# A change to a kernel

A Trainium2 kernel in Tile. Each change is traced through the code before it is run; then its result is given, and at the end why.

## The inputs

From the reference program:

~~~python
D_MODEL = 1024
BATCH = 1
SEQ = 1024
DEPTH = 1
DEC_BATCH = 8
DEC_SEQ = 1
PAST_LEN = 512
PAGE_SIZE = 128
D_MIX = D_MODEL
HEAD_DIM = 64
D_NSA = D_MIX // 2
N_HEADS = D_NSA // HEAD_DIM
N_KV = 2
GROUP = N_HEADS // N_KV
D_KV = 2 * N_KV * HEAD_DIM
CMP_BLOCK = 64
N_SELECT = 16
WINDOW = 512
Q_BLOCK = 64
D_POOL = D_MIX // 4
POOL_WINDOWS = (2, 4, 8, 16)
N_POOL_GROUPS = 4
POOL_GROUP_DIM = D_POOL // N_POOL_GROUPS
POOL_MAX = 16
D_GMLP = D_MIX - D_NSA - D_POOL
N_GMLP_GROUPS = 4
GMLP_GROUP_DIM = D_GMLP // N_GMLP_GROUPS
CHUNK = 128
D_IN = 2 * D_NSA + 3 * D_KV + 3 * N_HEADS + 2 * D_POOL + 3 * D_GMLP
EPS = 1e-6
NEG_INF = -1e30
SEL_FORCED = 1e4
SEL_INVALID = -1e4
kernel_name = 'hymba_nsa_pool_gmlp_step'
_first_inputs = setup_inputs
_narrow_inputs = setup_inputs
~~~

The reference program's inputs, by name, type and shape:

~~~text
x_prompt: float32 [1, 1024, 1024]
x_sample: float32 [8, 1, 1024]
cache_kv_cmp: float32 [1, 40, 128, 2, 2, 64]
cache_kv_sel: float32 [1, 40, 128, 2, 2, 64]
cache_kv_win: float32 [1, 8, 512, 2, 2, 64]
state_pool: float32 [1, 8, 15, 256]
page_table: int32 [8, 4]
norm_pre: float32 [1, 1024]
w_in: float32 [1, 1024, 3096]
cmp_pe: float32 [1, 2, 64, 64]
cmp_w1: float32 [1, 2, 64, 64]
cmp_w2: float32 [1, 2, 64, 64]
pool_w: float32 [1, 4, 64, 64]
pool_scale: float32 [1, 256]
gmlp_norm: float32 [1, 256]
gmlp_ws: float32 [1, 4, 128, 128]
gmlp_bs: float32 [1, 4, 128]
w_out: float32 [1, 1024, 1024]
norm_post: float32 [1, 1024]
~~~

## The kernel

This version passes the check below. Parts that the changes do not touch are left out, as marked.

~~~python
# ... lines 1 to 4 stand in the diff
from concourse import mybir
from concourse._compat import with_exitstack
F32 = mybir.dt.float32
F16 = mybir.dt.float16
I32 = mybir.dt.int32
AF = mybir.ActivationFunctionType
ALU = mybir.AluOpType
AX = mybir.AxisListType
NT = 1032
# ... lines 14 to 17 left out
(G_KSK, G_KWK, G_KSV, G_KWV, G_Q, G_KCK, G_KCV, G_ZC0, G_U0, G_ZC1, G_U1,
# ... lines 19 to 28 left out
    return o
NCT = _lay(CT, [("ts", 1024), ("tw", 640)])
NCP = _lay(CP, [("tc", 128), ("mc", 128), ("sl", 8), ("bm", 8),
                ("cnt", 32), ("qsc", 4)])
# ... lines 33 to 39 stand in the diff
    nc = tc.nc
    V, S, G, Y = nc.vector, nc.scalar, nc.gpsimd, nc.sync
    PS = bass.MemoryType.PSUM
    fp = ctx.enter_context(tc.tile_pool(name="fp", bufs=2, space=PS))
    sp = ctx.enter_context(tc.tile_pool(name="sp", bufs=2, space=PS))
    op = ctx.enter_context(tc.tile_pool(name="op", bufs=2, space=PS))
    C = tc.alloc_tile_pool(name="C", bufs=1, side="left")
    W = tc.alloc_tile_pool(name="W", bufs=1, side="left")
    X = tc.alloc_tile_pool(name="X", bufs=1, side="left")
    RW = tc.alloc_tile_pool(name="RW", bufs=1, side="right")
    D = tc.alloc_tile_pool(name="D", bufs=1, side="right")
# ... lines 51 to 55 left out
    hold = {}
    def bg_step():
        for g in list(bg):
            try:
                next(g)
            except StopIteration:
                bg.remove(g)
    def run_post(p):
# ... lines 64 to 69 stand in the diff
                bg.remove(r)
    def flush():
        while posts:
            run_post(posts.pop(0))
    def need(*keys):
        n = 0
        while any(k not in hold for k in keys):
            flush()
# ... lines 78 to 83 stand in the diff
    def settle():
        n = 0
        flush()
        while bg:
            bg_step()
            flush()
            n += 1
            assert n < 60
    def chunk(gen):
        r = next(gen, None)
        if r is None:
            return None
# ... lines 96 to 101 stand in the diff
            pass
    cpt = C.tile([128, NCP], F32, name="cpt")
    ctt = C.tile([128, NCT], F32, name="ctt")
    cdt = C.tile([128, NCD], F32, name="cdt")
    bstt = C.tile([128, 256], F32, name="bstt")
    gnb = D.tile([128, 256], F32, name="gnb")
    wst = C.tile([128, 2, 512], F16, name="wst")
    qa = C.tile([128, 8, 8, 128], F16, name="qa")
    ka = [C.tile([128, 2, 1024], F16, name=f"ka{b}") for b in range(2)]
    kl = [C.tile([128, NT], F16, name=f"kl{b}") for b in range(2)]
    vn = [C.tile([128, 18, 128], F16, name=f"vn{b}") for b in range(2)]
    mxg = C.tile([128, 2, 2, NT], F16, name="mxg")
    vnh = C.tile([128, 2, 8, 256], F16, tag="mxp", name="vnh")
    pct = C.tile([128, 16, 128], F16, name="pct")
    vbd = C.tile([128, 2, 512], F16, name="vbd")
    invg = C.tile([128, 8, 8, 3], F32, name="invg")
    rst = C.tile([128, 8], F32, name="rst")
# ... lines 119 to 128 stand in the diff
    one1 = C.tile([128, 128], F32, name="one1")
    oda = C.tile([128, 64], F32, name="oda")
    psc2 = C.tile([128, 2], F32, name="psc2")
    R = X.tile([128, NT], F32, name="R")
# ... lines 133 to 138 stand in the diff
    mp = D.tile([128, 2, 16], F32, name="mp")
    qd32 = D.tile([128, 4, 8], F32, name="qd32")
    qd = D.tile([128, 2, 8, 8], F16, name="qd")
    ptt = D.tile([1, 32], I32, name="ptt")
# ... lines 143 to 147 left out
    def ccd(name):
        o, n = CD[name]
        return cdt[:, o:o + n]
    def cce(name):
# ... lines 152 to 158 stand in the diff
    w2k = swl[:, :, 256:512]
    w2v = swl[:, :, 512:576]
    w2b = [swl[:, :, 576:704], swl[:, :, 704:832]]
# ... lines 162 to 168 stand in the diff
            Y.dma_start(rg, A["wvg"][:, :, 128:152])
            raw = (raw, rg)
        else:
            Y.dma_start(raw, A["wt"][gi])
        raws[gi] = raw
    def split_w(gi):
        raw = raws.pop(gi)
        if gi == "vg":
            ws = D.tile([128, 2, 8, 152], F16, tag="vs", name="wsvg", bufs=1)
            parts = ((raw[0], 0, 128), (raw[1], 128, 152))
        else:
            ws = X.tile([128, 2, 8, 128], F16, tag="ws", name=f"ws{gi}", bufs=2)
            parts = ((raw, 0, 128),)
# ... lines 182 to 187 stand in the diff
                V.scalar_tensor_tensor(ws[:, 1, :, a:b], r, 64.0, ws[:, 0, :, a:b], ALU.mult, ALU.subtract)
        wsp[gi] = ws
    def hilo(hi, lo, src):
        S.activation(hi, src, AF.Copy)
        V.tensor_tensor(lo, src, hi, ALU.subtract)
    xraw = {}
    def load_x(k):
        xraw[k] = t32(f"xr{k}")
        Y.dma_start(xraw[k], A["xT"][k])
# ... lines 197 to 201 left out
    def sq_x(k):
        x = xraw.pop(k)
        if k == 0:
            S.activation(acc, x, AF.Square)
        else:
            S.activation(x, x, AF.Square)
            (V if k > 5 else G).tensor_tensor(acc, acc, x, ALU.add)
    pgv = {}
    def page(b, j):
        n = b * 4 + j
        if n not in pgv:
            pgv[n] = Y.value_load(ptt[0:1, n:n + 1], min_val=0, max_val=39)
        return bass.ds(pgv[n], 1)
    draw = {}
    def load_cmp(b):
        t = D.tile([128, 2, 512], F32, tag="draw", name=f"cr{b}", bufs=2)
        for j in range(4):
            Y.dma_start(t[:, :, j * 128:(j + 1) * 128],
                        A["ccmp"][page(b, j)].rearrange("o p (r c) -> (o p) r c", r=2))
        draw["c", b] = t
    def load_kv(kv, b):
        t = D.tile([128, 2, 512], F32, tag="draw", name=f"{kv}r{b}", bufs=2)
        for j in range(4):
            Y.dma_start(t[:, 0, j * 128:(j + 1) * 128],
                        A["csel" + kv][page(b, j)].rearrange("o p c -> (o p) c"))
        Y.dma_start(t[:, 1], A["cwin" + kv][b])
        draw[kv, b] = t
    dloads = [("c", b) for b in range(8)] + [("k", b) for b in range(8)] + [("v", b) for b in range(8)]
    def nxt_load():
        if dloads:
            kind, b = dloads.pop(0)
# ... lines 233 to 236 left out
    def dhl(name):
        return D.tile([128, 2, 1024], F16, tag="dhl", name=name, bufs=2)
    def small_w():
        for o, n, dst in ((0, 832, swl), (832, 256, wpl)):
            r = D.tile([128, n], F32, tag="draw", name=f"swr{o}", bufs=2)
            Y.dma_start(r, A["sw"][:, o:o + n])
            S.activation(dst[:, 0], r, AF.Copy, scale=64.0)
            V.scalar_tensor_tensor(dst[:, 1], r, 64.0, dst[:, 0], ALU.mult, ALU.subtract)
        r2 = D.tile([128, 4, 128], F32, tag="draw", name="swr2", bufs=2)
        Y.dma_start(r2, A["sw"][:, 1088:1600].rearrange("p (g i) -> p g i", g=4))
# ... lines 247 to 250 left out
    S.dma_start(cdt, A["cd"])
    acc = t32("acc")
    load_w(G_KSK)
    load_x(0)
    load_w(G_KWK)
# ... lines 256 to 261 stand in the diff
    split_w(G_KWK)
    pa = [sp.tile([128, 1024], F32, tag="s", name=f"pa{i}") for i in range(2)]
    pf = [fp.tile([128, 512], F32, tag="f", name=f"pf{i}") for i in range(2)]
    def t_mms(ps, ws, c, k, st, en):
# ... lines 266 to 271 left out
    ws0, ws1 = wsp[G_KSK], wsp[G_KWK]
    for k in range(8):
# ... lines 274 to 284 left out
        if k == 5:
            Y.dma_start(cet, A["ce"])
# ... lines 287 to 290 left out
    Y.dma_start(cpt, A["cp"])
    Y.dma_start(ptt, A["pt"])
    Y.dma_start(pett, A["cx"][:, 0:128])
    nxt_load()
    nxt_load()
    Y.dma_start(gnb, A["cx"][:, 128:384])
    Y.dma_start(bstt, A["cx"][:, 384:640])
    ws2 = wsp[G_KSV]
    p2 = op.tile([128, 512], F32, tag="o", name="p2")
    pq = op.tile([128, 512], F32, tag="o", name="pq")
    for k in range(4):
        t_mms(p2[:, :CH], ws2, 0, k, k == 0, False)
    for i in range(8):
        mm(pq[:, i:i + 1], acc[:, i * 128:i * 128 + 128], one1[:, 0:1], True, True)
    mm(pq[0:8, 8:9], acc[:, 1024:NT], one1[:, 0:1], True, True)
    ssd = D.tile([8, 1], F32, name="ssd")
    rsd = D.tile([8, 1], F32, name="rsd")
    V.tensor_scalar(ssq, pq[:, 0:8], 1.0 / 1024, EPS, ALU.mult, ALU.add)
    G.tensor_tensor(rst, ssq, nhalf[:, 0:8], ALU.pow)
    V.tensor_scalar(ssd, pq[0:8, 8:9], 1.0 / 1024, EPS, ALU.mult, ALU.add)
    G.tensor_tensor(rsd, ssd, nhalf[0:8, 0:1], ALU.pow)
    dg = t32("dg", [128, 8, 128])
# ... lines 313 to 316 left out
    for k in range(4, 8):
        t_mms(p2[:, :CH], ws2, 0, k, False, k == 7)
    for q, (a, b, l, r) in enumerate(((0, 512, one1, dg[:, 0:4]), (512, 1024, one1, dg[:, 4:8]),
                                      (1024, NT, one1[0:8], dgd))):
# ... lines 321 to 330 left out
    def post_k(b, t):
        G.dma_start(A[("o_ks", "o_kw")[b]][0], t)
        kh = t32(f"kh{b}", [128, NT], F16)
        S.activation(kh, t, AF.Copy)
        V.tensor_tensor(kl[b], t, kh, ALU.subtract)
        for d in range(2):
            for k in range(2):
                G.dma_start(ka[b][d * 64:d * 64 + 64, k], kh[k * 64:k * 64 + 64, 0:1024])
        V.tensor_copy(knw[b][:, 0], kh[:, 1024:NT])
        V.tensor_copy(knw[b][:, 1], kl[b][:, 1024:NT])
    def post_v(b, t):
        G.dma_start(A[("o_ks", "o_kw")[b]][1], t)
        vh = D.tile([128, 2, 1152], F16, tag="vs", name=f"vh{b}", bufs=1)
        G.memset(vh[:, :, NT:1152], 0.0)
        hilo(vh[:, 0, :NT], vh[:, 1, :NT], t)
        Y.dma_start_transpose(out=vn[b], in_=vh.rearrange("p a c -> p (a c)"))
    def post_q(g, t):
# ... lines 348 to 351 left out
        V.tensor_copy(qd32[:, g], t[:, 1024:NT])
# ... lines 353 to 355 left out
    for gg, b in ((g0, 0), (g1, 1)):
        t = t32(f"tk{b}")
# ... lines 358 to 364 left out
    nx2 = {a: b for a, b in zip(order, order[2:])}
    def prefetch(gi):
        if gi in nxt:
            split_w(nxt[gi])
# ... lines 369 to 374 stand in the diff
        for c in range(3):
            if c == 0 and pre is not None:
                evac(t, pre, c, scale)
                continue
            ps = fp.tile([128, 512], F32, tag="f", name=f"ps{gi}_{c}")[:, :CH]
# ... lines 380 to 386 left out
    def compress(jobs, nm, fin):
        ps = sp.tile([128, 1024], F32, tag="s", name=f"cps{nm}")
# ... lines 389 to 393 left out
        def done():
            th = D.tile([128, 1024], F32, tag="th", name=f"th{nm}", bufs=1)
# ... lines 396 to 402 left out
    def add_pe(b):
        x = draw["c", b]
        for r in range(2):
            xv = x[:, r].rearrange("p (n c) -> p n c", c=64)
            G.tensor_tensor(xv, xv, pet[:, r].unsqueeze(1).to_broadcast([128, 8, 64]), ALU.add)
    def prep(kind, b):
        x = draw.pop((kind, b))
# ... lines 410 to 413 left out
    def dec_cmp():
# ... lines 415 to 418 left out
        for b in range(8):
# ... lines 420 to 423 left out
            hl = chl.pop(("c", b))
            yield compress([(r, hl, r * 512, ms[:, r, b * 8:b * 8 + 8]) for r in range(2)], f"d{b}", f"cd{b}")
    kchl = {}
    def post_kc(r, t):
        G.dma_start(A["o_kc"][r], t)
        x = t32(f"xk{r}", [128, 1024])
        V.tensor_tensor(x.rearrange("p (n c) -> p n c", c=64), t[:, 0:1024].rearrange("p (n c) -> p n c", c=64),
                        pet[:, r].unsqueeze(1).to_broadcast([128, 16, 64]), ALU.add)
        hl = t32(f"kch{r}", [128, 2, 1024], F16)
        hilo(hl[:, 0], hl[:, 1], x)
        kchl[r] = hl
    def prompt_cmp():
# ... lines 436 to 461 left out
        def done():
# ... lines 463 to 470 left out
            vb = t32("vb", [128, 8, 64])
            V.tensor_tensor(vb, vc.unsqueeze(1).to_broadcast([128, 8, 64]),
                            ccp("bm").unsqueeze(2).to_broadcast([128, 8, 64]), ALU.mult)
            hilo(vbd[:, 0], vbd[:, 1], vb.rearrange("p s d -> p (s d)"))
            hold["kvc"] = 1
# ... lines 476 to 481 stand in the diff
            for s in range(8):
                o = ps[:, t4 * 128 + s * 16:t4 * 128 + s * 16 + 16]
                mm(o, qa[:, i, s], kca[:, 0, s % 2], True, False)
                mm(o, qa[:, i, s], kca[:, 1, s % 2], False, True)
        def done():
            B4 = [128, 4, 8, 16]
            t = t32(f"ct{bt}", B4)
            tab = ccp("tc").rearrange("p (i n) -> p i n", n=16)[:, bt * 4:bt * 4 + 4]
            mk = ccp("mc").rearrange("p (i n) -> p i n", n=16)[:, bt * 4:bt * 4 + 4]
            tf = t.rearrange("p i s n -> p (i s) n")
            m = W.tile([128, 32], F32, tag="cm", name=f"cm{bt}", bufs=1)
            m3 = m.rearrange("p (i s) -> p i s", s=8)
# ... lines 494 to 499 stand in the diff
            V.tensor_tensor(t, t, ccp("sl").unsqueeze(1).unsqueeze(3).to_broadcast(B4), ALU.mult)
            S.activation(tq, tq, AF.Exp)
            yield
# ... lines 503 to 508 left out
            hl = t32(f"chl{bt}", [128, 2, 512], F16)
            tt = t.rearrange("p i s n -> p (i s n)")
            S.activation(hl[:, 0], tt, AF.Copy)
            yield
# ... lines 513 to 518 stand in the diff
        for k in range(2):
            a = k * 64
            src = qd32[a:a + 64].rearrange("p g b -> p b g")
            V.tensor_copy(qd[a:a + 64, 0, :, k * 4:k * 4 + 4], src)
# ... lines 523 to 525 left out
    def dec_gates():
        xdr = D.tile([128, 2, 8, 64], F16, tag="th", name="xdr", bufs=1)
        for h, xx in ((0, xh), (1, xl)):
            for k in range(8):
                V.tensor_copy(xdr[:, h, k].rearrange("p (b h) -> p b h", h=8),
                              xx[k][:, 1024:NT].unsqueeze(2).to_broadcast([128, 8, 8]))
# ... lines 532 to 538 left out
        def done():
# ... lines 540 to 543 left out
            V.tensor_tensor(rr, R[0:64, 1024:NT], cce("oneh")[0:64], ALU.mult)
# ... lines 545 to 556 left out
    def dec_k():
        st = sp.tile([128, 2, 8, 4, 16], F32, tag="s", name="st")
        for b in range(8):
# ... lines 560 to 563 left out
            hl = chl.pop(("k", b))
# ... lines 565 to 569 left out
            def done(b=b):
                both = D.tile([128, 2, 4, 16, 8], F32, tag="th", name="stl", bufs=1)
# ... lines 572 to 579 left out
    def dec_soft():
# ... lines 581 to 618 left out
        def done_b():
            pd = D.tile([128, 640], F32, tag="th", name="pd", bufs=1)
# ... lines 621 to 633 left out
            Y.dma_start_transpose(out=ptd, in_=ph.rearrange("p h c -> p (h c)"))
# ... lines 635 to 641 left out
        def done_c():
# ... lines 643 to 653 left out
            Y.dma_start_transpose(out=pcd, in_=pch.rearrange("p h c -> p (h c)"))
            hold["pcd"] = pcd
        yield 0.15, done_c
    def dec_v():
# ... lines 658 to 660 left out
        for b in range(8):
            if b < 7:
                prep("v", b + 1)
            hl = chl.pop(("v", b))
            if b == 0:
# ... lines 666 to 669 left out
                p2 = pcd[:, 0]
                mm(od[:, 0], vcd[:, 0], p2, False, False)
                mm(od[:, 0], vcd[0:64, 1], p2[0:64], False, False)
# ... lines 673 to 690 left out
    def d_mms(ps, ws, c0):
        for k in range(8):
            w0, w1 = ws[:, 0, k, c0:c0 + 128], ws[:, 1, k, c0:c0 + 128]
            mm(ps, w0, xh[k][:, 1024:NT], k == 0, False)
            mm(ps, w0, xl[k][:, 1024:NT], False, False)
            mm(ps, w1, xh[k][:, 1024:NT], False, k == 7)
    yza_t = {}
    def vgroup():
        big = C.tile([128, 2, 8, 256], F32, tag="yza", name="vbig")
# ... lines 700 to 714 left out
        def done_d(ps=ps):
            V.scalar_tensor_tensor(vnd, ps[:, 0:16].rearrange("p (f b) -> p f b", f=2), 1.0 / 64,
                                   R[:, 1024:NT].unsqueeze(1).to_broadcast([128, 2, 8]), ALU.mult, ALU.mult)
            sqd = D.tile([128, 16], F32, name="sqd")
            vf = vnd.rearrange("p f b -> p (f b)")
            V.tensor_tensor(sqd, vf, vf, ALU.mult)
            hold["sqd"] = sqd
        yield 1.3, done_d
        yield 0, None
        ps = op.tile([128, 512], F32, tag="o", name="vsps")
        sqd = hold["sqd"]
        mm(ps[:, 0:16], cce("bones"), sqd, True, True)
# ... lines 727 to 733 stand in the diff
            for f in range(2):
                V.tensor_scalar(vnd[:, f], vnd[:, f], ccd("gn")[:, f:f + 1], None, ALU.mult)
            G.dma_start(A["o_gvs"], vnd)
        yield 0.1, done_s
# ... lines 738 to 752 left out
    def vnorm():
        big = yza_t.pop("v")
# ... lines 755 to 757 left out
        ss = D.tile([128, 8, 4], F32, name="vss")
        V.tensor_reduce(ss, sq.rearrange("p t (g c) -> p (t g) c", c=64), AX.X, ALU.add)
        r2 = D.tile([128, 8], F32, name="vr2")
        V.tensor_tensor(r2, rst, rst, ALU.mult)
# ... lines 762 to 768 stand in the diff
        v4 = v32.rearrange("p t (g c) -> p (t g) c", c=64)
        V.tensor_tensor(v4, v4, ssf.unsqueeze(2).to_broadcast([128, 32, 64]), ALU.mult)
        yield
        V.tensor_tensor(v32, v32, gnb.unsqueeze(1).to_broadcast([128, 8, 256]), ALU.mult)
# ... lines 773 to 775 left out
        G.dma_start(A["o_gv"], v32[:, 7])
        hold["vn"] = 1
    def zagroup(c):
        prefetch(G_ZA + c)
        if c == 0:
            need("vn")
            yza_t["z"] = C.tile([128, 8, 512], F32, tag="yza", name="yza")
# ... lines 783 to 797 left out
        yield from half(1)
        ps = fp.tile([128, 512], F32, tag="f", name=f"zdps{c}")
        d_mms(ps[:, 0:8], ws, 0)
        def done_d():
            zt = C.tile([128, 2, 8], F32, tag="zt", name=f"zt{c}", bufs=2)
            V.scalar_tensor_tensor(zt[:, 0], ps[:, 0:8], 1.0 / 64, R[:, 1024:NT], ALU.mult, ALU.mult)
# ... lines 804 to 808 left out
        yield from half(0)
    def dec_mix():
# ... lines 811 to 814 left out
            V.tensor_tensor(t[a:a + 64], oda[a:a + 64].rearrange("p (b k g) -> p k g b", k=2, g=4)[:, k],
                            yzd[a:a + 64], ALU.mult)
        V.tensor_scalar(t, t, 2.0 ** -11, None, ALU.mult)
        hilo(md[:, 0], md[:, 1], t)
# ... lines 819 to 829 stand in the diff
    def post_u(f2):
        def f(t):
# ... lines 832 to 850 stand in the diff
            for n4 in range(4):
                n = h * 4 + n4
                for g2 in range(2):
                    g = f2 * 2 + g2
# ... lines 855 to 867 left out
    def post_pin(f2):
        def f(t):
            while "mxg0" not in hold or "mxg1" not in hold:
                yield
            if "mx" not in hold:
                hold["mx"] = C.tile([128, 2, 2, NT], F16, tag="mxp", name="mxp")
            hl = hold["mx"][:, f2]
            dsh = W.tile([128, 8, 16], F32, tag="dsh", name=f"dsh{f2}", bufs=1)
# ... lines 876 to 881 stand in the diff
                    G.memset(ab[:, :, 0:16], 0.0)
                    G.tensor_copy(a[:, 16:17], t[:, 0:1])
                    G.tensor_tensor(a[:, 17:528], t[:, 1:512], t[:, 0:511], ALU.add)
                else:
                    G.tensor_tensor(a[:, 2:528], t[:, 498:1024], t[:, 497:1023], ALU.add)
                if f2 == 0:
                    G.tensor_tensor(b[64:128, 16:528], a[64:128, 16:528], a[64:128, 14:526], ALU.add)
                else:
                    l4, l8 = (16, 16) if h == 0 else (4, 8)
# ... lines 891 to 899 stand in the diff
                    r = slice(k * 64, k * 64 + 64)
                    w = (2, 4, 8, 16)[f2 * 2 + k]
                    src = (a, b)[k]
# ... lines 903 to 910 left out
                if h == 1:
                    dd = W.tile([128, 2, 8], F32, tag="sd", name=f"sd{f2}", bufs=1)
                    V.tensor_copy(dsh[:, :, 15], t[:, 1024:NT])
                    G.dma_start(A["o_ps"][f2], dsh[:, :, 1:16])
                    for k in range(2):
                        r = slice(k * 64, k * 64 + 64)
                        w = (2, 4, 8, 16)[f2 * 2 + k]
                        V.tensor_reduce(dd[r, 0], dsh[r, :, 16 - w:16], AX.X, ALU.add)
                        V.scalar_tensor_tensor(dd[r, 1], dd[r, 0], 1.0 / w, t[r, 1024:NT], ALU.mult, ALU.subtract)
# ... lines 920 to 927 stand in the diff
        yield from wait(f"dh{f2}", f"zb{f2}")
        mxp = hold["mx"]
        hl = mxp[:, f2]
        y = hold.pop(f"zb{f2}")
        w = wpl[:, :, f2 * 128:f2 * 128 + 128]
# ... lines 933 to 939 stand in the diff
            c0 = c * CH
            mm(ps, w[:, 0], hl[:, 0, c0:c0 + CH], True, False)
            mm(ps, w[:, 0], hl[:, 1, c0:c0 + CH], False, False)
# ... lines 943 to 950 left out
    def weave(main, side, per):
        owed = 0.0
        while True:
# ... lines 954 to 957 left out
            owed += c
            while side and owed >= per:
                owed -= per
                if chunk(side[0]) is None:
                    side.pop(0)
# ... lines 963 to 967 left out
    weave(tgroup(G_KSV, 1.0 / 64, lambda t: post_v(0, t), pre=p2[:, :CH]), side, PARAM["p0"])
    weave(tgroup(G_KWV, 1.0 / 64, lambda t: post_v(1, t)), side, PARAM["p0"])
    weave(vgroup(), side, PARAM["p0"])
    side.append(dec_gates())
    for g in range(4):
        weave(group_q(g), side, PARAM["p1"])
    flush()
    dec_q()
    side += [dec_k(), dec_soft()]
    weave(tgroup(G_KCK, 1.0 / 64, lambda t: post_kc(0, t)), side, PARAM["p2"])
    weave(tgroup(G_KCV, 1.0 / 64, lambda t: post_kc(1, t)), side, PARAM["p2"])
    side += [prompt_cmp(), dec_v()]
    Y.dma_start(ctt, A["ct"])
    for c in range(4):
        weave(zagroup(c), side, PARAM["p3"])
    while side:
        drain(side.pop(0))
    settle()
# ... lines 986 to 991 stand in the diff
        return (0, i + 1, 0), (1, n, i + 1)
    def qk(u):
        i, s0, nh = u
        nt = i + 1 + min(i + 1, 5)
        P = AT.tile([128, nh, nt * 128], F32, tag="P", name=f"P{i}_{s0}", bufs=2)
        sm = AT.tile([128, nh, 4], F32, tag="sm", name=f"sm{i}_{s0}", bufs=4)
        for h in range(nh):
# ... lines 999 to 1025 left out
    def norm_a(u, P, sm):
        i, s0, nh = u
        nt = i + 1 + min(i + 1, 5)
        V.scalar_tensor_tensor(sm[:, :, 2:4], sm[:, :, 2:4], 1e-30, invg[:, i, s0:s0 + nh, 1:3], ALU.max, ALU.mult)
        V.reciprocal(sm[:, :, 2:4], sm[:, :, 2:4])
        H = AT.tile([128, 2, nh, nt * 128], F16, tag="H", name=f"H{i}_{s0}", bufs=2)
        for h in range(nh):
# ... lines 1033 to 1036 left out
    def norm_b(u, P, sm, H):
        i, s0, nh = u
        nt = i + 1 + min(i + 1, 5)
        for h in range(nh):
# ... lines 1041 to 1044 left out
        pt = AT.tile([128, 2 * nh * nt, 128], F16, tag="T", name=f"T{i}_{s0}", bufs=3)
        Y.dma_start_transpose(out=pt, in_=H.rearrange("p a h c -> p (a h c)"))
        return pt
    obank = {}
    def pv(u, pt):
        i, s0, nh = u
# ... lines 1051 to 1054 left out
        for h in range(nh):
# ... lines 1056 to 1059 left out
            for br, n, off in spans(i):
                for j in range(n):
# ... lines 1062 to 1065 left out
                    mm(o[:, 0:64], pt[:, nh * nt + q], vn[br][:, kt, c], False, False)
        if (s0 + nh) % 4 == 0:
# ... lines 1068 to 1074 left out
    def combine(i, h):
        ob = obank.pop((i, h)).rearrange("p (s h d) -> p s h d", h=2, d=64)
        c = slice(h * 256, h * 256 + 256)
        t = AT.tile([128, 4, 64], F32, tag="mt", name=f"mt{i}_{h}", bufs=1)
# ... lines 1079 to 1082 left out
        if h == 0:
            hold["mh"] = AT.tile([128, 2, 512], F16, tag="mh", name=f"mh{i}", bufs=1)
# ... lines 1085 to 1088 left out
        if h == 1:
            Y.dma_start_transpose(out=qa[:, i], in_=hl.rearrange("p a c -> p (a c)"))
            hold[f"ma{i}"] = qa[:, i]
    wo = {}
    forder = (6, 7, 5, 4, 0, 1, 2, 3)
    def open_out():
        X.release()
        outp["O"] = tc.alloc_tile_pool(name="O", bufs=1, side="left", reuse_waits="tile")
        outp["gpb"] = outp["O"].tile([128, 1024], F32, name="gpb")
# ... lines 1098 to 1129 stand in the diff
                yield
                for x in forder[q - 1:q + 1]:
                    wo[x] = outp[x]
    def mixl(f, hl, i):
# ... lines 1134 to 1136 left out
        return t[:, (f - 4) % 2, hl, i * 128:i * 128 + 128]
    def outproj(i):
        O = outp["O"]
        xr = O.tile([128, 1024], F32, tag="xr", name=f"xr{i}", bufs=1)
# ... lines 1141 to 1146 stand in the diff
            G.tensor_scalar(sq[:, 2:3], sq[:, 2:3], 1.0 / 1024, 4096 * EPS, ALU.mult, ALU.add)
            G.tensor_tensor(sq[:, 3:4], sq[:, 2:3], nhalf[:, 0:1], ALU.pow)
# ... lines 1149 to 1154 stand in the diff
            for q, f in enumerate(forder):
                while f not in wo:
                    yield 0, None
                yield from wait(("mxg0", "mxg1", "mxp1", "mxp0")[q] if q < 4 else f"ma{i}")
                mm(ps, mixl(f, 0, i), wo[f][:, 0, c], q == 0, False)
                mm(ps, mixl(f, 0, i), wo[f][:, 1, c], False, False)
                mm(ps, mixl(f, 1, i), wo[f][:, 0, c], False, q == 7)
                if q < 7 and (q == 3 or len(wo) < 8):
# ... lines 1163 to 1169 stand in the diff
                if n == 1:
                    return fin()
            yield 2.6, done
    def dec_out():
        O = outp["O"]
        yield from wait("mxp0", "mxp1", "mxg0", "mxg1")
        while len(wo) < 8:
            yield 0, None
        ps = fp.tile([128, 512], F32, tag="f", name="dops")
        for dt in range(8):
            o = ps[:, dt * 8:dt * 8 + 8]
            for f in range(8):
                if f < 4:
                    r = md[:, 0, f], md[:, 1, f]
                else:
                    t = hold["mx"] if f < 6 else mxg
                    r = t[:, (f - 4) % 2, 0, 1024:NT], t[:, (f - 4) % 2, 1, 1024:NT]
                w = wo[f][:, :, dt * 128:dt * 128 + 128]
# ... lines 1188 to 1192 left out
        o32 = O.tile([128, 8, 8], F32, name="do32")
        both = W.tile([128, 2, 64], F32, tag="dsh", name="dsq", bufs=1)
        sq = both[:, 0]
        xsd = both[:, 1].rearrange("p (a b) -> p a b", a=8)
        Y.dma_start(xsd, A["xTs"])
        def done():
            S.activation(sq, ps[:, 0:64], AF.Square)
            V.tensor_copy(o32.rearrange("p a b -> p (a b)"), ps[:, 0:64])
            hold["dsq"] = 1
        yield 2.6, done
        yield from wait("dsq")
        ps2 = fp.tile([128, 512], F32, tag="f", name="dops2")
        mm(ps2[:, 0:64], one1, sq, True, True)
        def fin():
# ... lines 1207 to 1209 left out
            G.tensor_tensor(r, r, nhalf[:, 0:8], ALU.pow)
            yield
            V.tensor_tensor(o32, o32, r.unsqueeze(1).to_broadcast([128, 8, 8]), ALU.mult)
            V.tensor_tensor(o32, o32, ccd("gpost").unsqueeze(2).to_broadcast([128, 8, 8]), ALU.mult)
            V.tensor_tensor(o32, o32, xsd, ALU.add)
            Y.dma_start(A["o_yd"], o32)
        yield 0.2, fin
    units = []
    for i in range(7, -1, -1):
        nh = (4, 2, 2, 1, 1, 1, 1, 1)[i]
        units += [(i, s, nh) for s in range(0, 8, nh)]
    fill = []
    def take(budget):
        while budget > 0 and fill:
            c = chunk(fill[0])
            if c is None:
                fill.pop(0)
                continue
            if c == 0:
                break
            budget -= c
        return min(budget, 0.0)
    def mixed(a, b, *keys):
        yield from wait(*keys)
# ... lines 1234 to 1238 left out
        yield from b
# ... lines 1240 to 1247 left out
             mixed(tgroup(G_ZB0, 1.0 / 64, post_silu("zb0")), iter(()), "mxp1"),
             open_out(), poolmm(0)]
    pend = {}
    n = len(units)
# ... lines 1252 to 1257 stand in the diff
            H = norm_a(u, P, sm)
        if st < n:
            pend[units[st]] = qk(units[st])
# ... lines 1261 to 1272 stand in the diff
            e = v[1] + v[2]
            if e % 4 == 0:
                run_post(lambda: combine(v[0], v[1] // 4))
            if e == 8:
                fill.append(outproj(v[0]))
    fill.insert(1, dec_out())
    while fill:
        take(1.0)
        bg_step()
    settle()
    for p in (AT, RW, outp["O"], W, C):
# ... lines 1284 to 1310 left out
    for f2 in range(2):
# ... lines 1312 to 1336 left out
_SPEC = {
    "o_y": (1024, 1024), "o_yd": (128, 8, 8), "o_kc": (2, 128, NT), "o_ks": (2, 128, NT), "o_kw": (2, 128, NT),
# ... lines 1339 to 1341 left out
def _layout(inp):
# ... lines 1343 to 1348 left out
    r["xT"] = c(xT.reshape(8, 128, NT))
# ... lines 1350 to 1366 left out
    wo = a["w_out"][0]
    wo = np.concatenate([wo[:512].reshape(2, 4, 64, 1024).transpose(1, 0, 2, 3).reshape(512, 1024), wo[512:]])
    r["wo"] = c(wo.reshape(8, 128, 1024))
# ... lines 1370 to 1406 left out
def kernel(**inputs):
    import concourse.bacc as bacc
    from concourse.bass_utils import run_bass_kernel_spmd
    nc = bacc.Bacc("TRN2", target_bir_lowering=False, num_devices=1)
    arrays = {f"in_{k}_dram": v for k, v in _layout(inputs).items()}
    A = {}
    for k, v in arrays.items():
        A[k[3:-5]] = nc.dram_tensor(k, v.shape, mybir.dt.from_np(v.dtype), kind="ExternalInput").ap()
    for k, shape in _SPEC.items():
        A[k] = nc.dram_tensor(f"{k}_dram", shape, F32, kind="ExternalOutput").ap()
    with tile.TileContext(nc) as tc:
        tile_hymba(tc, A)
# ... lines 1419 to 1422 left out
    kv = {n: o[n].transpose(2, 0, 1).reshape(NT, 2, 2, 64) for n in ("o_kc", "o_ks", "o_kw")}
# ... lines 1424 to 1432 left out
~~~

## The check

Each version is built for the chip and then run in the instruction-level simulator with its race detector on. The run must end, and the outputs must be finite and agree with the reference within bounds. A version can fail by a data race, a semaphore race, a deadlock, NaN or inf, wrong values, a read of memory that it has not written, or a refusal by the build. The simulator fills memory that was never written with NaN and refuses most reads of bytes that still belong to an earlier tile. Tile gives a tile its slot at its first write; tiles of one tag take their slots in the order in which the code first writes them, while other ready work may be reordered; a deadlock over slots is found when the kernel is built. The race detector takes semaphore waits and drains, with what follows from them, as order. Queue order serves between TensorE's matmuls and transposes, except in the row-tile case below; on another engine it does not order a compute instruction's write after an earlier compute instruction's read, whatever the distance. It also counts as data races, when nothing orders them, two engines on one PSUM bank and 32-partition quadrant, reads included; two matmuls from different row tiles of one tiling mode into one bank and quadrant; and two Pool instructions in which different Q7 cores both read or both write the same 16 partitions, the cores being counted from each operand's start partition. A wait on an engine's compute instruction covers its earlier compute instructions. Most reads of SBUF or PSUM bytes last written under another tensor's name are refused, padding included.

## Change 1, to the kernel above

~~~diff
--- before.py
+++ after.py
@@ -1,4 +1,5 @@
 from contextlib import ExitStack
+from inspect import isgeneratorfunction
 import numpy as np
 import concourse.bass as bass
 import concourse.tile as tile
@@ -33,7 +34,7 @@
 NCE = _lay(CE, [("ident", 128), ("bones", 128), ("tril", 128), ("oneh", 8), ("td", 520), ("tcd", 64),
                 ("gsel", 24), ("nsl", 1)])
 NCD = _lay(CD, [("gpre", 8), ("gpost", 8), ("psc", 2), ("gn", 2), ("ws0", 2), ("bs0", 2)])
-PARAM = {"step": 5.0, "p0": 4.0, "p1": 4.0, "p2": 1.8, "p3": 2.5}
+PARAM = {"step": 4.8, "p0": 4.0, "p1": 4.0, "p2": 1.8, "p3": 2.5}
 NCX = 128 + 256 + 256
 @with_exitstack
 def tile_hymba(ctx: ExitStack, tc: tile.TileContext, A: dict):
@@ -64,6 +65,8 @@
         r = p() if p is not None else None
         if r is not None:
             bg.append(r)
+            if not isgeneratorfunction(p):
+                return
             try:
                 next(r)
             except StopIteration:
@@ -78,6 +81,19 @@
             bg_step()
             n += 1
             assert n < 60, keys
+    live = [0]
+    now = [0.0]
+    pool = [0.0]
+    def later(us):
+        pool[0] = max(pool[0], now[0]) + us
+        return pool[0]
+    def until(t):
+        while now[0] < t:
+            yield
+    def busy(n=1):
+        return "attn" in hold and live[0] + n > 5
+    def grab(n=1):
+        live[0] += n
     def wait(*keys):
         while any(k not in hold for k in keys):
             yield 0, None
@@ -96,6 +112,7 @@
         flush()
         if r[1] is not None:
             posts.append(r[1])
+        now[0] += r[0]
         return r[0]
     def drain(gen):
         while chunk(gen) is not None:
@@ -119,10 +136,9 @@
     rsn = C.tile([128, 8], F32, name="rsn")
     rsh = C.tile([128, 8], F32, name="rsh")
     rsc = C.tile([128, 8], F32, name="rsc")
-    ssq = C.tile([128, 8], F32, name="ssq")
     md = C.tile([128, 2, 4, 8], F16, name="md")
     yzd = C.tile([128, 4, 8], F32, name="yzd")
-    nhalf = C.tile([128, 32], F32, name="nhalf")
+    nhalf = C.tile([128, 8], F32, name="nhalf")
     kca = C.tile([128, 2, 2, 16], F16, name="kca")
     vnd = C.tile([128, 2, 8], F32, name="vnd")
     wpl = C.tile([128, 2, 256], F16, name="wpl")
@@ -133,6 +149,8 @@
     xh = [X.tile([128, NT], F16, name=f"xh{k}") for k in range(8)]
     xl = [X.tile([128, NT], F16, name=f"xl{k}") for k in range(8)]
     cet = D.tile([128, NCE], F32, name="cet")
+    ssq = D.tile([128, 8], F32, name="ssq")
+    nhalf32 = D.tile([128, 32], F32, name="nhalf32")
     pett = D.tile([128, 128], F32, name="pett")
     swl = D.tile([128, 2, 832], F16, name="swl")
     ms = D.tile([128, 2, 64], F32, name="ms")
@@ -152,7 +170,7 @@
         o, n = CE[name]
         return cet[:, o:o + n]
     def t32(name, shape=None, dt=F32):
-        return W.tile(shape or [128, NT], dt, tag="t32", name=name, bufs=4)
+        return W.tile(shape or [128, NT], dt, tag="t32", name=name, bufs=5)
     pet = pett.rearrange("p (r c) -> p r c", r=2)
     bst = bstt.rearrange("p (f i) -> p f i", f=2)
     w1b = [swl[:, :, 0:128], swl[:, :, 128:256]]
@@ -162,7 +180,7 @@
     raws = {}
     wsp = {}
     def load_w(gi):
-        raw = RW.tile([128, 8, 128], F32, tag="raw", name=f"raw{gi}", bufs=2)
+        raw = D.tile([128, 8, 128], F32, tag="draw", name=f"raw{gi}", bufs=2) if gi == G_KWK else RW.tile([128, 8, 128], F32, tag="raw", name=f"raw{gi}", bufs=1)
         if gi == "vg":
             Y.dma_start(raw, A["wvg"][:, :, 0:128])
             rg = D.tile([128, 8, 24], F32, name="rawg")
@@ -182,6 +200,7 @@
         for r, a, b in parts:
             S.activation(ws[:, 0, :, a:b], r, AF.Copy, scale=64.0)
             if "attn" in hold:
+                later(3.8)
                 G.tensor_scalar(r, r, 64.0, None, ALU.mult)
                 G.tensor_tensor(ws[:, 1, :, a:b], r, ws[:, 0, :, a:b], ALU.subtract)
             else:
@@ -256,6 +275,7 @@
     load_x(1)
     load_x(2)
     V.memset(nhalf, -0.5)
+    V.memset(nhalf32, -0.5)
     V.memset(one1, 1.0)
     split_w(G_KSK)
     split_x(0)
@@ -369,6 +389,9 @@
         if gi in nx2:
             load_w(nx2[gi])
     def tgroup(gi, scale, post, pre=None):
+        while busy(2):
+            yield 0, None
+        grab()
         prefetch(gi)
         ws = wsp[gi]
         t = t32(f"t{gi}")
@@ -476,6 +499,9 @@
         yield 0.35, done
     def cmp_attn(bt):
         yield from wait("kvc", "invg")
+        while busy(3):
+            yield 0, None
+        grab(2)
         ps = fp.tile([128, 512], F32, tag="f", name=f"sc{bt}")
         for t4 in range(4):
             i = bt * 4 + t4
@@ -494,6 +520,7 @@
             mb = m.unsqueeze(2).to_broadcast([128, 32, 16])
             V.tensor_tensor(t, ps.rearrange("p (i s n) -> p i s n", s=8, n=16),
                             tab.unsqueeze(2).to_broadcast(B4), ALU.add)
+            yield
             V.tensor_reduce(m, tf, AX.X, ALU.max)
             V.tensor_tensor(tf, tf, mb, ALU.subtract)
             tq = t.rearrange("p i s n -> p i (s n)")
@@ -513,6 +540,7 @@
             V.tensor_tensor(hl[:, 1], tt, hl[:, 0], ALU.subtract)
             Y.dma_start_transpose(out=pct[:, bt * 8:bt * 8 + 8], in_=hl.rearrange("p h c -> p (h c)"))
             hold[f"pct{bt}"] = 1
+            grab(-2)
         yield 1.7, done
     def dec_q():
         V.memset(qd, 0.0)
@@ -727,7 +755,7 @@
         def done_s(ps=ps):
             vf = vnd.rearrange("p f b -> p (f b)")
             V.tensor_scalar(sqd, ps[:, 0:16], 1.0 / 64, EPS, ALU.mult, ALU.add)
-            G.tensor_tensor(sqd, sqd, nhalf[:, 0:16], ALU.pow)
+            G.tensor_tensor(sqd, sqd, nhalf32[:, 0:16], ALU.pow)
             yield
             yield
             V.tensor_tensor(vf, vf, sqd, ALU.mult)
@@ -762,7 +790,7 @@
         V.tensor_tensor(ss, ss, r2.unsqueeze(2).to_broadcast([128, 8, 4]), ALU.mult)
         V.tensor_scalar(ss, ss, 1.0 / 64, EPS, ALU.mult, ALU.add)
         ssf = ss.rearrange("p t g -> p (t g)")
-        G.tensor_tensor(ssf, ssf, nhalf, ALU.pow)
+        G.tensor_tensor(ssf, ssf, nhalf32, ALU.pow)
         yield
         yield
         V.tensor_tensor(ss, ss, rst.unsqueeze(2).to_broadcast([128, 8, 4]), ALU.mult)
@@ -819,11 +847,19 @@
         yield 0, None
     def post_silu(nm):
         def f(t):
+            while busy():
+                yield
+            grab()
             y = t32(f"y{nm}")
             S.activation(y, t, AF.Tanh, scale=0.5)
             yield
-            G.tensor_scalar(y, y, 1.0, None, ALU.add)
-            G.tensor_tensor(y, y, t, ALU.mult)
+            if nm[1] == "b":
+                V.scalar_tensor_tensor(y, y, 1.0, t, ALU.add, ALU.mult)
+            else:
+                G.tensor_scalar(y, y, 1.0, None, ALU.add)
+                G.tensor_tensor(y, y, t, ALU.mult)
+                yield from until(later(4.0))
+            grab(-1)
             yield
             hold[nm] = y
         return f
@@ -832,19 +868,27 @@
             while f"zc{f2}" not in hold:
                 yield
             G.tensor_tensor(t, t, hold.pop(f"zc{f2}"), ALU.mult)
+            grab(-1)
+            yield from until(later(2.3))
             hold[f"w{f2}"] = t
         return f
     def gmlp(f2):
         yield from wait("vn", f"w{f2}")
+        while busy():
+            yield 0, None
+        grab()
         yc = t32(f"yc{f2}")
         def fin():
             V.tensor_scalar(yc[:, 1024:NT], vnd[:, f2], ccd("ws0")[:, f2:f2 + 1], ccd("bs0")[:, f2:f2 + 1],
                             ALU.mult, ALU.add)
             G.tensor_tensor(yc, yc, hold.pop(f"w{f2}"), ALU.mult)
+            grab(-1)
+            yield from until(later(2.3))
             yield
             S.activation(mxg[:, f2, 0], yc, AF.Copy)
             G.tensor_tensor(mxg[:, f2, 1], yc, mxg[:, f2, 0], ALU.subtract)
-            yield
+            grab(-1)
+            yield from until(later(3.3))
             hold[f"mxg{f2}"] = 1
         for h in range(2):
             ps = fp.tile([128, 4, 128], F32, tag="f", name=f"gp{f2}{h}")
@@ -876,6 +920,9 @@
             Y.dma_start(dsh[:, :, 0:15], A["stT"][f2])
             G.dma_start(A["o_pp"][f2], t[:, 1009:1024])
             for h in range(2):
+                while busy():
+                    yield
+                grab()
                 ab = t32(f"ab{f2}{h}", [128, 2, 528])
                 a, b = ab[:, 0], ab[:, 1]
                 if h == 0:
@@ -891,9 +938,7 @@
                     G.tensor_tensor(b[:, l4:528], a[:, l4:528], a[:, l4 - 2:526], ALU.add)
                     G.tensor_tensor(a[:, l8:528], b[:, l8:528], b[:, l8 - 4:524], ALU.add)
                     G.tensor_tensor(b[64:128, 16:528], a[64:128, 16:528], a[64:128, 8:520], ALU.add)
-                yield
-                if f2 == 1:
-                    yield
+                yield from until(later(4.8 if f2 else 2.4))
                 df = a[:, 16:528]
                 c = slice(h * 512, h * 512 + 512)
                 for k in range(2):
@@ -920,8 +965,11 @@
                     S.activation(hl[:, 0, 1024:NT], dd[:, 1], AF.Copy)
                 yield
                 G.tensor_tensor(hl[:, 1, c], df, hl[:, 0, c], ALU.subtract)
+                tend = later(1.2)
+                grab(-1)
             V.tensor_tensor(hl[:, 1, 1024:NT], dd[:, 1], hl[:, 0, 1024:NT], ALU.subtract)
-            yield
+            grab(-1)
+            yield from until(tend)
             hold[f"dh{f2}"] = 1
         return f
     def poolmm(f2):
@@ -933,7 +981,8 @@
         def fin():
             S.activation(mxp[:, f2, 0], y, AF.Copy)
             G.tensor_tensor(mxp[:, f2, 1], y, mxp[:, f2, 0], ALU.subtract)
-            yield
+            grab(-1)
+            yield from until(later(3.3))
             hold[f"mxp{f2}"] = 1
         for c in range(3):
             ps = fp.tile([128, 512], F32, tag="f", name=f"pp{f2}{c}")[:, :CH]
@@ -986,6 +1035,7 @@
     D.release()
     AT = tc.alloc_tile_pool(name="AT", bufs=1, side="right", reuse_waits="tile")
     outp = {}
+    live[0] = 0
     hold["attn"] = 1
     def spans(i):
         n = min(i + 1, 5)
@@ -1098,32 +1148,51 @@
         bg.append(split_wo())
         yield 0.1, None
     def early_wo():
-        for q in range(2):
-            load_wo(q)
+        load_wo(0)
         yield 0.1, None
     wor = {}
+    wow = set()
+    wot = {}
     def load_wo(q, pool=None):
         f = forder[q]
         if pool is None:
-            wor[f] = RW.tile([128, 1024], F32, tag="raw", name=f"wor{f}", bufs=2)
+            wor[f] = RW.tile([128, 1024], F32, tag="raw", name=f"wor{f}", bufs=1)
         else:
             wor[f] = t32(f"wor{f}", [128, 1024])
-        Y.dma_start(wor[f], A["wo"][f])
+            wow.add(f)
+        later(1.5)
+        wot[f] = now[0] + 5.0
+        G.dma_start(wor[f], A["wo"][f])
     def split_wo():
-        load_wo(2, W)
+        todo = list(range(1, 8))
+        def more():
+            while todo and sum(free):
+                if free[0]:
+                    free[0] = 0
+                    load_wo(todo.pop(0))
+                elif busy():
+                    return
+                else:
+                    free[1] -= 1
+                    grab()
+                    load_wo(todo.pop(0), W)
+        free = [0, 2]
+        more()
         for q, f in enumerate(forder):
+            while f not in wor or now[0] < wot[f]:
+                yield
+                more()
             raw = wor.pop(f)
             w = outp["O"].tile([128, 2, 1024], F16, name=f"wo{f}")
             S.activation(w[:, 0], raw, AF.Copy, scale=64.0)
             V.scalar_tensor_tensor(w[:, 1], raw, 64.0, w[:, 0], ALU.mult, ALU.subtract)
-            if q < 2:
-                load_wo(q + 4)
-            elif q < 4:
-                load_wo(q + 4, W)
+            if f in wow:
+                grab(-1)
+                free[1] += 1
+            else:
+                free[0] = 1
+            more()
             if q == 1:
-                while "dh0" not in hold:
-                    yield
-                load_wo(3, W)
                 Y.dma_start(outp["gpb"], A["gpb"])
             outp[f] = w
             if q % 2:
@@ -1141,6 +1210,9 @@
         Y.dma_start(xr, A["xn"][i * 128:(i + 1) * 128])
         sq = O.tile([128, 4], F32, tag="sq", name=f"sq{i}", bufs=2)
         rows = {}
+        while busy():
+            yield 0, None
+        grab()
         def fin():
             o32 = rows[0]
             G.tensor_tensor(sq[:, 2:3], sq[:, 0:1], sq[:, 1:2], ALU.add)
@@ -1149,6 +1221,7 @@
             yield
             V.scalar_tensor_tensor(o32, o32, sq[:, 3:4], xr, ALU.mult, ALU.add)
             Y.dma_start(A["o_y"][i * 128:(i + 1) * 128], o32)
+            grab(-1)
         for n in range(2):
             ps = fp.tile([128, 512], F32, tag="f", name=f"op{i}{n}")
             c = slice(n * 512, n * 512 + 512)
@@ -1163,7 +1236,7 @@
                     yield (0.65 if len(wo) < 8 else 2.6), None
             def done(n=n, c=c, ps=ps):
                 if n == 0:
-                    rows[0] = RW.tile([128, 1024], F32, tag="raw", name=f"o32{i}", bufs=2)
+                    rows[0] = t32(f"o32{i}", [128, 1024])
                 o32 = rows[0]
                 S.activation(o32[:, c], ps, AF.Square, accum_out=sq[:, n:n + 1])
                 V.tensor_tensor(o32[:, c], ps, outp["gpb"][:, c], ALU.mult)
@@ -1252,6 +1325,8 @@
     owed = 0.0
     G.dma_start(A["o_kww"], A["cwin"])
     for st in range(n + 3):
+        t0 = now[0]
+        flush()
         u = units[st - 1] if 1 <= st <= n else None
         if u is not None:
             P, sm = pend[u]
@@ -1261,12 +1336,14 @@
         if u is not None:
             pend[u] = norm_b(u, P, sm, H)
         bg_step()
-        flush()
         if st >= n:
             take(PARAM["step"])
         else:
             i, s0, nh = units[st]
-            owed = take(owed + PARAM["step"] - 0.19 * nh * (i + 1 + min(i + 1, 5)))
+            size = nh * (i + 1 + min(i + 1, 5))
+            now[0] += 0.19 * size
+            owed = take(owed + PARAM["step"] - 0.19 * size)
+            now[0] = max(now[0], t0 + 0.33 * size + 0.8)
         if st >= 3:
             v = units[st - 3]
             pv(v, pend.pop(v))
~~~

### Trace

1. Hunks in order.
- `isgeneratorfunction` is imported; `PARAM["step"]` goes 5.0 to 4.8.
- `run_post` returns before the first `next(r)` when `p` is a plain function that returned a generator.
- New Python state: `live`, `now`, `pool`, with `later`, `until`, `busy`, `grab`. `chunk` advances `now`.
- `ssq` moves from C to D; `nhalf` shrinks to [128, 8]; new `nhalf32` [128, 32] in D, memset, read by `done_s` and `vnorm`.
- Tag `t32` goes to 5 bufs; tag `raw` goes to 1; G_KWK's raw goes to D's tag `draw`.
- `tgroup`, `cmp_attn`, `post_silu`, `post_u`, `gmlp`, `post_pin`, `poolmm`, `split_wo`, `outproj` count t32 tiles. `cmp_attn.done` gains a `yield`.
- `post_silu` for "zb" uses one Vector instruction.
- `load_wo` issues from `G`; the weight schedule is rewritten; `o32` moves from `raw` to `t32`.
- The main loop flushes at its top and advances `now`.

2. Constants. `V.memset(nhalf32, -0.5)` precedes both readers. `done_s` reads 16 columns and `vnorm` 32, both before `D.release()`, since `need("vn")` runs in `zagroup(0)`. The remaining printed `nhalf` reads take at most 8 columns: `nhalf[:, 0:8]`, `nhalf[0:8, 0:1]`, `nhalf[:, 0:1]`. `ssq` is written and read at the start. Hidden readers cannot be judged. The printed ones have their bytes under the right name.

3. Space. W grows by 1032*4 = 4128 bytes, RW shrinks by 4096. C loses 32 for `ssq` and 96 from `nhalf`; D gains 32 + 128. The net is +64 bytes before the release and -96 afterwards. `o32` needs 4096 of a 4128-byte slot. The total cannot be formed from the printed lines; the growth is small.

4. One `raw` slot. Does a second raw get written before the first is split? KSK takes `raw`, KWK takes `draw` (8*128*4 = 4096 bytes, equal to the [2, 512] tiles there), and both are split before the later draw loads. In `prefetch`, `split_w(nxt[gi])` is traced before `load_w(nx2[gi])`, so the old raw's reads are in the program before the new write: one raw outstanding. `early_wo` formerly filled both `raw` slots, which required that no unsplit raw remained; now it takes the single slot in the same place. The initial load in the omitted loop at k<8 is not visible. No cycle follows from printed lines.

5. Count of t32. Is any of the five slots exceeded? At `live[0] = 0`, `settle()` has finished the earlier posts. `tgroup` waits for live ≤ 3 and takes one. For zc0: t makes 1, `y` makes 2, `grab(-1)` after the product leaves 1. U0's t makes 2; `post_u` reads zc0 last and leaves 1, w0. `gmlp` adds yc (2), drops w0 (1), then yc (0) after the low half. `cmp_attn` takes two for `ct` and `chl` and returns both after the transpose is traced. `post_pin` holds t plus one `ab`, returning each after its last printed read. `poolmm.fin` returns zb. Every `grab(-1)` follows the last traced reader, so a sixth tile's first write always comes after reads that can finish by themselves.

6. Weights. `free = [0, 2]`: `load_wo(0)` owns `raw`; `more()` loads q = 1 and 2 into W if not `busy()`. Splitting q = 0 sets `free[0] = 1`, and `more()` loads q = 3 into `raw`; splitting q = 1 returns a W credit and loads the next. `wor.pop(f)` is guarded by `f not in wor`. At q = 7, `todo` is empty and all are split. The DMA on `G` is a plain fp32 copy; Tile waits for the slot and for completion. The Trainium skill says a transpose beside ordinary DMAs needs nothing, so Y's transposes stay legal.

7. Can the Python scheduling stick? `until` ends only as `now` grows. Each step with `st < n` ends at `t0 + 0.33*size + 0.8` or later, so 50 units give well over 200 us in total, and first-phase fill is roughly 100 us against a budget near 240 - 0.19*528 = 140. In the final `while fill`, `now` grows only through chunks; a head yielding 0 while `split_wo` awaits `wot` would loop. That needs the weights to be still in flight after the last unit. At about three loads per 5 us they take some ten steps after `open_out()`, which the list, printed in part, places near the end of the first phase. The margin looks adequate, though outproj(7..) yields nothing until the first of them arrive. In the last `settle`, at most `outproj.fin` and `dec_out.fin` remain, neither with `until`, so the 60 limit holds.

8. `busy` circles. With `attn` in `hold`, a `tgroup` starts only with live ≤ 3, leaving a slot for its `y` or `ab`. `split_wo` can borrow two but returns them by time alone. `outproj` comes after `poolmm(0)` in `fill`, so the pins and zb tiles are gone or finishing. `post_pin` awaiting `mxg` holds one t; `gmlp` asks for one more. No closed circle appears.

9. Deferred posts. `run_post(lambda: combine(...))` may now leave `combine` unstarted. The next iteration runs `bg_step()` before `pv`, so the bank of tag `o` is read in program order before that iteration's matmuls. `outproj.done` issues its PSUM reads itself and defers only `fin`. `cmp_attn.done` is a generator function and reads `ps` before its new `yield`; the write and reads of `m` move together. `dec_q` after `flush()` needs `post_q`'s `qd32` copy: no yield is printed in `post_q`, but three to seven of its lines are omitted. `post_k`, `post_v` and `post_kc` contain no yield.

10. Flush position. Posts traced in `take` now flush at the top of the next step, after `pv`, which uses tag `o`, not `f`. `chunk` still flushes before appending, so at most one unflushed post holds an `f` bank while the next generator writes the second. At the end, `settle()` flushes. The readers follow their matmuls by Tile's dependencies.

11. Operands. `V.scalar_tensor_tensor(y, y, 1.0, t, ALU.add, ALU.mult)` yields (y+1)*t, the same value as the two `G` lines, SBUF fp32 with equal start partitions. In `outproj.done`, writing `o32` into W keeps Square first and the product over it second, in the same order as before.

12. Weighing. No certain fault was found. The riskiest new access is the t32 slot taken by `o32` and the weight loads, closed by `grab`/`busy` with each decrement after the last reader. What remains is a stall in the final loop, or an omitted line that keeps a deferred post or a raw outstanding. The forecast is a pass.

Verdict before the run: it passes the check (chance of passing: 70 in 100).

### Result

The version passed the check.

## Why change 1 passed

A near version deadlocked:

~~~text
DeadlockException: Deadlock detected!
Tile ab11_5693 (needed by I-5694, InstTensorTensor from kernel.py::890) is waiting for a slot of tag 't32' of pool 'W' (bufs=4); all of that tag's slots are held by t14_5617, t16_5017, t17_5422, yzb1_5611.
Tile s4_4_0_5958 (needed by I-5959, InstMatmult from kernel.py::54) is waiting for a slot of tag 's' of pool 'sp' (bufs=2); all of that tag's slots are held by s4_3_0_5898, s4_3_1_5903.
Tile dsh0_5858 (needed by I-5859, InstDMACopy from kernel.py::880) is waiting for a slot of tag 'dsh' of pool 'W' (bufs=1); all of that tag's slots are held by dsh1_5406.
[cut]
~~~

From that version to this one (the hunks that bear on the fault; 20 others are left out):

~~~diff
--- before.py
+++ after.py
@@ -82,4 +82,17 @@
             n += 1
             assert n < 60, keys
+    live = [0]
+    now = [0.0]
+    pool = [0.0]
+    def later(us):
+        pool[0] = max(pool[0], now[0]) + us
+        return pool[0]
+    def until(t):
+        while now[0] < t:
+            yield
+    def busy(n=1):
+        return "attn" in hold and live[0] + n > 5
+    def grab(n=1):
+        live[0] += n
     def wait(*keys):
         while any(k not in hold for k in keys):
@@ -156,5 +171,5 @@
         return cet[:, o:o + n]
     def t32(name, shape=None, dt=F32):
-        return W.tile(shape or [128, NT], dt, tag="t32", name=name, bufs=4)
+        return W.tile(shape or [128, NT], dt, tag="t32", name=name, bufs=5)
     pet = pett.rearrange("p (r c) -> p r c", r=2)
     bst = bstt.rearrange("p (f i) -> p f i", f=2)
@@ -373,4 +390,7 @@
             load_w(nx2[gi])
     def tgroup(gi, scale, post, pre=None):
+        while busy(2):
+            yield 0, None
+        grab()
         prefetch(gi)
         ws = wsp[gi]
@@ -824,9 +848,17 @@
     def post_silu(nm):
         def f(t):
+            while busy():
+                yield
+            grab()
             y = t32(f"y{nm}")
             S.activation(y, t, AF.Tanh, scale=0.5)
             yield
-            G.tensor_scalar(y, y, 1.0, None, ALU.add)
-            G.tensor_tensor(y, y, t, ALU.mult)
+            if nm[1] == "b":
+                V.scalar_tensor_tensor(y, y, 1.0, t, ALU.add, ALU.mult)
+            else:
+                G.tensor_scalar(y, y, 1.0, None, ALU.add)
+                G.tensor_tensor(y, y, t, ALU.mult)
+                yield from until(later(4.0))
+            grab(-1)
             yield
             hold[nm] = y
@@ -881,4 +921,7 @@
             G.dma_start(A["o_pp"][f2], t[:, 1009:1024])
             for h in range(2):
+                while busy():
+                    yield
+                grab()
                 ab = t32(f"ab{f2}{h}", [128, 2, 528])
                 a, b = ab[:, 0], ab[:, 1]
@@ -925,6 +966,9 @@
                 yield
                 G.tensor_tensor(hl[:, 1, c], df, hl[:, 0, c], ALU.subtract)
+                tend = later(1.2)
+                grab(-1)
             V.tensor_tensor(hl[:, 1, 1024:NT], dd[:, 1], hl[:, 0, 1024:NT], ALU.subtract)
-            yield
+            grab(-1)
+            yield from until(tend)
             hold[f"dh{f2}"] = 1
         return f
@@ -938,5 +982,6 @@
             S.activation(mxp[:, f2, 0], y, AF.Copy)
             G.tensor_tensor(mxp[:, f2, 1], y, mxp[:, f2, 0], ALU.subtract)
-            yield
+            grab(-1)
+            yield from until(later(3.3))
             hold[f"mxp{f2}"] = 1
         for c in range(3):
@@ -991,4 +1036,5 @@
     AT = tc.alloc_tile_pool(name="AT", bufs=1, side="right", reuse_waits="tile")
     outp = {}
+    live[0] = 0
     hold["attn"] = 1
     def spans(i):
~~~

The easiest break is tag `t32`. In the near version `ab11` waited while `t14`, `t16`, `t17` and `yzb1` held all four slots, with no check before `ab = t32(...)`.

The message shows the circle only in part. `yzb1` is read last in `poolmm(1)`, which waits for `dh1`, and `dh1` is set only after `ab11` is used. `dsh0` waits for `dsh1` (`bufs=1`), which `post_pin(1)` also has to finish with. Hence one held `t` is likely that of `post_pin(0)` and another that of `post_pin(1)`. The remaining one is likely the input of `post_silu("zb1")`, whose product is traced after a `yield`, possibly behind the stuck Pool add. The build printed no such mapping.

This version gives the tag `bufs=5` and counts its tiles. With `attn` in `hold`, `tgroup` starts only under `while busy(2)`, so at `live[0]` of at most 3. `post_silu` and each half of `post_pin` pass `while busy(): yield` before taking a tile. `grab(-1)` follows the last traced reader. A writer that would overflow is therefore not traced until an earlier tile's readers are. The rules come from the section on the check and the message: a slot goes at first write, in code order, and Tile finds the cycle while building. Which one of these lines suffices alone was not run.

On a chip. No chip run of this version is shown, and a pass in the simulator leaves that open.

The trace in hindsight. Step 5 decided it: the `t32` count against five slots, with every decrement after a traced reader. Step 3 is false on the slot size: `ab` is [128, 2, 528] in fp32, which is 4224 bytes, and the slots of a tag take the size of its largest tile, so W grows by at least 4224 bytes, not 4128; its conclusion that the growth is small stands. Recounted: at least +160 bytes before `D.release()` and at least 0 after, total size 528, 50 units, at least 214.24 us of counted time and a budget of about 140.

Step 8 never took the case of both `post_pin` tiles with `yzb1` alive and the single `dsh` slot, which is likely where the near version stuck. Steps 4 and 9 leaned on left-out lines; step 7 guessed the fill time and the "ten steps". The pass settles, for this build and simulator run, the doubts about the final loop, the single `raw` slot and the deferred posts.

To carry over. When generators interleave tiles of one tag, list the tiles alive at each first write together with any other single-slot tag their owners hold, and check that the writer is traced only after the readers that free a slot.
